# A change to a kernel

A Trainium2 kernel in Tile. Each change is traced through the code before it is run; then its result is given, and at the end why.

## The inputs

From the reference program:

~~~python
D_MODEL = 2048
BATCH = 1
SEQ = 256
DEPTH = 1
DEC_BATCH = 1
DEC_SEQ = 32
PAST_LEN = 256
CHUNK = 64
MIX_WIDTH = D_MODEL // 2
SB_HEADS = 8
SB_HEAD_DIM = MIX_WIDTH // SB_HEADS
SB_BLOCK = 128
LRU_WIDTH = MIX_WIDTH
LRU_BLOCKS = 8
LRU_BLOCK_DIM = LRU_WIDTH // LRU_BLOCKS
LRU_CONV = 4
LRU_C = 8.0
SSD_INNER = MIX_WIDTH
SSD_HEAD_DIM = 64
SSD_HEADS = SSD_INNER // SSD_HEAD_DIM
SSD_GROUPS = 2
SSD_STATE = 128
SSD_CONV = 4
SSD_CONV_DIM = SSD_INNER + 2 * SSD_GROUPS * SSD_STATE
N_BRANCH = 3
N_MEM = 256
XA_HEADS = 4
XA_HEAD_DIM = D_MODEL // XA_HEADS
D_FF = 5632
FFN_CONV = 3
NORM_EPS = 1e-6
IN_SIZES = (MIX_WIDTH, MIX_WIDTH, MIX_WIDTH, LRU_WIDTH, LRU_WIDTH, SSD_INNER, SSD_CONV_DIM, SSD_HEADS, N_BRANCH * D_MODEL)
IN_COLS = sum(IN_SIZES)
IN_SPLITS = tuple(int(s) for s in np.cumsum(IN_SIZES)[:-1])
kernel_name = 'hybrid_stickbreak_rglru_ssd_streaming_step'
~~~

The reference program's inputs, by name, type and shape:

~~~text
x_prompt: float32 [1, 256, 2048]
x_sample: float32 [1, 32, 2048]
mem_prompt: float32 [1, 256, 2048]
cache_sb_k: float32 [1, 1, 256, 8, 128]
cache_sb_v: float32 [1, 1, 256, 8, 128]
cache_mem_k: float32 [1, 1, 256, 4, 512]
cache_mem_v: float32 [1, 1, 256, 4, 512]
state_lru_conv: float32 [1, 1, 3, 1024]
state_lru_h: float32 [1, 1, 1024]
state_ssd_conv: float32 [1, 1, 3, 1536]
state_ssd: float32 [1, 1, 16, 64, 128]
state_ffn_conv: float32 [1, 1, 2, 11264]
norm_mix: float32 [1, 2048]
w_in: float32 [1, 2048, 13840]
lru_conv_w: float32 [1, 4, 1024]
lru_conv_b: float32 [1, 1024]
lru_wa: float32 [1, 8, 128, 128]
lru_ba: float32 [1, 1024]
lru_wx: float32 [1, 8, 128, 128]
lru_bx: float32 [1, 1024]
lru_lam: float32 [1, 1024]
ssd_conv_w: float32 [1, 4, 1536]
ssd_conv_b: float32 [1, 1536]
ssd_dt_bias: float32 [1, 16]
ssd_a_log: float32 [1, 16]
ssd_d: float32 [1, 16]
ssd_norm: float32 [1, 1024]
w_branch: float32 [1, 3, 1024, 2048]
w_out: float32 [1, 2048, 2048]
norm_xattn: float32 [1, 2048]
norm_mem: float32 [1, 2048]
w_xq: float32 [1, 2048, 2048]
w_xk: float32 [1, 2048, 2048]
w_xv: float32 [1, 2048, 2048]
w_xo: float32 [1, 2048, 2048]
norm_ffn: float32 [1, 2048]
w_up: float32 [1, 2048, 11264]
ffn_conv_w: float32 [1, 3, 11264]
ffn_conv_b: float32 [1, 11264]
w_down: float32 [1, 5632, 2048]
norm_final: float32 [2048]
~~~

## The kernel

This version passes the check below. Parts that the changes do not touch are left out, as marked.

~~~python
from contextlib import ExitStack
import concourse.bass as bass
import concourse.tile as tile
from concourse import mybir
from concourse._compat import with_exitstack
F32 = mybir.dt.float32
F32R = mybir.dt.float32r
F16 = mybir.dt.float16
BF16 = mybir.dt.bfloat16
I32 = mybir.dt.int32
AF = mybir.ActivationFunctionType
ALU = mybir.AluOpType
AX = mybir.AxisListType
P = 128
NP_ = 256
NS_ = 32
T = NP_ + NS_
D = 2048
KD = D // P
MIXK = 8
DFF = 5632
NFF = DFF // P
EPS = 1e-6
NEG = -1e30
LNEXP_SET = 6
_COLS = {}
# ... lines 27 to 35 left out
NPAR = _n
_OUTS = (
# ... lines 38 to 42 left out
RG_ENDS = (3, 7)
NRAW, NWH, NT, NU, NS, NSD = 5, 6, 55, 66, 13, 3
R_IN, R_UP = 9, 6
SLOT = 12
FED = 5
SCALE_BITS = (77 + 127) << 23
UNSCALE_BITS = (127 - 77) << 23
HALF_EXP = 0x7F800000
class Op:
    def __init__(self, n):
        self.h, self.l, self.inv = [None] * n, [None] * n, None
class Unit:
    def __init__(self, done, banks=1):
        self.done = done
        self.banks = banks
        self.ps = self.inv = self.inv2 = self.both = None
class Item:
    def __init__(self, mode, srcs, segs, op=None, more=0, needs=(), pre=None, group=None, run=None, both=False):
        self.mode, self.srcs, self.segs, self.op, self.more, self.both = mode, srcs, segs, op, more, both
        self.needs, self.pre, self.group, self.run = needs, pre, group, run
        self.n = sum(x.shape[1] for x in srcs)
        self.mms = 24 if mode != "s" and group else 3 * self.n // P
        self.raw = self.h = self.l = self.sq = self.scale = self.inv = None
class Group:
    def __init__(self, n):
        self.n, self.got, self.sq, self.scale, self.inv = n, 0, None, None, None
class Ready:
    def __init__(self, h, l, n):
        self.h, self.l, self.n = h, l, n
    def __call__(self):
        return self
    @property
    def over(self):
        return None not in self.h[:self.n] and None not in self.l[:self.n]
class Step:
    def __init__(self, gen):
        self.gen, self.over, self.wait = gen, False, 0
    def step(self):
        if self.wait:
            self.wait -= 1
        elif not self.over:
            try:
                self.wait = (next(self.gen) or 1) - 1
            except StopIteration:
                self.over = True
@with_exitstack
def encoder_step(ctx: ExitStack, tc: tile.TileContext, A):
    nc = tc.nc
    const = ctx.enter_context(tc.tile_pool(name="const", bufs=1))
    wr_p = ctx.enter_context(tc.tile_pool(name="wr", bufs=NRAW))
    wh_p = ctx.enter_context(tc.tile_pool(name="wh", bufs=NWH))
    t_p = ctx.enter_context(tc.tile_pool(name="t", bufs=NT))
    u_p = ctx.enter_context(tc.tile_pool(name="u", bufs=NU))
    s_p = ctx.enter_context(tc.tile_pool(name="s", bufs=NS))
    q_p = ctx.enter_context(tc.tile_pool(name="q", bufs=48))
    gsq_p = ctx.enter_context(tc.tile_pool(name="gsq", bufs=4))
    mm_p = ctx.enter_context(tc.tile_pool(name="mm", bufs=7 - NSD, space=bass.MemoryType.PSUM))
    z_p = ctx.enter_context(tc.tile_pool(name="z", bufs=1, space=bass.MemoryType.PSUM))
    sd_p = ctx.enter_context(tc.tile_pool(name="sd", bufs=NSD, space=bass.MemoryType.PSUM))
    count = [0]
    def nm(x):
        count[0] += 1
        return f"{x}{count[0]}"
    def tt(dtype=F32, name="t"):
        return t_p.tile([P, T], dtype, tag="t", name=nm(name))
    def ut(name):
        return u_p.tile([P, T], F16, tag="u", name=nm(name))
    def small(name, n=1, dtype=F32):
        return q_p.tile([P, n], dtype, tag="q", name=nm(name))
    def st(name="s", dtype=F32):
        return s_p.tile([P, 512], dtype, tag="s", name=nm(name))
    live = {"sd": 0, "mm": 0}
    def sd():
        live["sd"] += 1
        return sd_p.tile([P, 512], F32, tag="sd", name=nm("sd"))
    def room(n=1):
        while live["sd"] + n > NSD:
            yield
    def free(n=1):
        live["sd"] -= n
    V, G, PE = nc.vector, nc.gpsimd, nc.tensor
    def act(out, in_, f, **kw):
        return nc.scalar.activation(out, in_, f, **kw)
    def load_lnexp():
        return nc.scalar.add_instruction(mybir.InstLoadActFuncSet(
            name=nc.get_next_instruction_name(), act_func_set_id=LNEXP_SET, ins=[], outs=[],
            engine=mybir.EngineType.Activation))
    def mm3(out, a, ca, b, cb, start, stop):
        mm(out, a[0][:, ca], b[0][:, cb], start, False)
        mm(out, a[0][:, ca], b[1][:, cb], False, False)
        mm(out, a[1][:, ca], b[0][:, cb], False, stop)
    def log1p(out, e, u):
        V.tensor_scalar(u, e, 1.0, None, ALU.add)
        act(out, u, AF.Ln)
        stt(u, u, -1.0, e, ALU.add, ALU.subtract)
        V.tensor_tensor(out, out, u, ALU.subtract)
    def mm(out, lhsT, rhs, start, stop):
        PE.matmul(out, lhsT, rhs, start=start, stop=stop, skip_group_check=True)
    def stt(out, a, s, b, op0, op1):
        V.scalar_tensor_tensor(out, a, s, b, op0, op1)
    def load(dst, src):
        nc.sync.dma_start(dst, src)
    def f32(x):
        return x.bitcast(F32)
    gmix = const.tile([P, 16], F32, name="gmix")
    par = const.tile([P, NPAR], F32, name="par")
    def pc(name, i=0, n=1):
        o, _ = _COLS[name]
        return par[:, o + i:o + i + n]
    eps = const.tile([P, 1], F32, name="eps")
    one = const.tile([P, 1], F32, name="one")
    tiny = const.tile([P, 1], F32, name="tiny")
    ones = const.tile([P, P], F32, name="ones")
    nones = const.tile([P, P], F32, name="nones")
    ntri = const.tile([P, P], F32R, name="ntri")
    ident = const.tile([P, P], F32, name="ident")
    bones = const.tile([P, P], BF16, name="bones")
    junk = const.tile([P, 2048], BF16, name="junk")
# ... lines 161 to 171 left out
    def sum_squares(src, out, n):
        with nc.allow_low_precision(reason="the exponent of the sum is what counts"):
            act(junk[:, 0:n], src, AF.Square, accum_out=out)
    def total_mm(ps, sq, n):
        if n > 1:
            b = small("sum", 2, BF16)
            with nc.allow_low_precision(reason="the exponent of the sum is what counts"):
                V.tensor_reduce(b[:, 0:1], sq, AX.X, ALU.add)
            sq = b[:, 0:1]
        mm(ps[:, 0:1], bones, sq, True, True)
    def total_e(ps):
        e = small("e", 1, I32)
        V.tensor_scalar(e, ps[:, 0:1].bitcast(I32), 1, HALF_EXP, ALU.logical_shift_right, ALU.bitwise_and)
        return e
# ... lines 186 to 199 left out
    def scale_of(e, less=0):
        s = small("scale", 1, I32)
        act(s, e, AF.Copy, scale=-1.0, bias=float(SCALE_BITS - (less << 23)))
        return s.bitcast(F32)
    def unscale_of(e, more=0):
        s = small("inv", 1, I32)
        G.tensor_scalar(s, e, float(UNSCALE_BITS + (more << 23)), None, ALU.add)
        return s.bitcast(F32)
    def split_high16(y, n=T, scale=None):
        h = ut("h")
        if scale is None:
            act(h[:, 0:n], y, AF.Copy)
        else:
            act(h[:, 0:n], y, AF.Copy, scale=scale)
        return h
    def split_low16(h, y, n=T, scale=None):
        l = ut("l")
        if scale is None:
            V.tensor_sub(l[:, 0:n], y, h[:, 0:n])
        else:
            stt(l[:, 0:n], y, scale, h[:, 0:n], ALU.mult, ALU.subtract)
        return l
    def split_tiles(op, make, count, pace=1, n=T):
        late = []
        for i in range(0, count, pace):
            now = []
            for k in range(i, min(i + pace, count)):
                y, scale = make(k)
                now.append((k, y, scale, split_high16(y, n, scale)))
            for k, y, scale, h in late:
                op.l[k] = split_low16(h, y, n, scale)
# ... lines 231 to 236 left out
    def split_op(op, ys, sq, pace=1):
        e = yield from total(sq, len(ys))
        scale, op.inv = scale_of(e), unscale_of(e)
        yield
        yield from split_tiles(op, lambda i: (ys[i][:, 0:T], scale), len(ys), pace)
    items = []
    raw_at, sq_at, sc_at, split_at = [0], [0], [0], [0]
    def fetch_w():
        it = items[raw_at[0]]
        if it.pre:
            it.pre()
        it.raw = wr_p.tile([P, 2048], F32, tag="wr", name=nm("wr"))
        at = 0
        for x in it.srcs:
            w = x.shape[1]
            load(it.raw[:, at:at + w], x)
            at += w
        raw_at[0] += 1
    def square_w():
        it = items[sq_at[0]]
        sq_at[0] += 1
        if it.mode == "r" or (it.mode == "h" and it.group):
            return
        g = it.group
        if g and g.sq is None:
            g.sq = gsq_p.tile([P, 4], BF16, tag="gsq", name=nm("gsq"))
        it.sq = g.sq[:, g.got:g.got + 1] if g else small("sq", 2, BF16)[:, 0:1]
        sum_squares(it.raw[:, 0:it.n], it.sq, it.n)
        if g:
            g.got += 1
    def scale_mm(spare):
        it = items[sc_at[0]]
        sc_at[0] += 1
        g = it.group
        it.z = None
        if it.mode == "h" and not (g and g.scale is not None):
            it.z = spare if spare is not None else z_p.tile([P, 512], F32, tag="z", name=nm("z"))
            total_mm(it.z, g.sq if g else it.sq, g.n if g else 1)
        return it
    def scale_e(it):
        if it.z is not None:
            it.e = total_e(it.z)
    def scale_w(it):
        g = it.group
        if it.z is not None:
            it.scale, it.inv = scale_of(it.e), unscale_of(it.e, it.more)
            if g:
                g.scale, g.inv = it.scale, it.inv
        elif it.mode == "h":
            it.scale, it.inv = g.scale, g.inv
    def high_on_dve(i):
        if i < i_ssd or i_br[2] < i < i_xk - 10 or i_xq < i < i_ffn:
            return i % 2 == 0
        if i < i_br[2]:
            return i % 3 == 0
        if i < i_xk + 2:
            return False
        return i % 3 == 0
    def split_high():
# ... lines 296 to 298 left out
        if it.mode == "r":
            it.h = wh_p.tile([P, 1024], F32R, tag="wh", name=nm("wh"))
            act(it.h[:, 0:n], it.raw[:, 0:n], AF.Copy)
        elif it.mode == "h":
            it.h = wh_p.tile([P, 2048], F16, tag="wh", name=nm("wh"))
# ... lines 304 to 308 left out
    def split_low(it):
        n = it.n
        if it.mode == "r":
            it.l = wh_p.tile([P, 1024], F32R, tag="wh", name=nm("wl"))
            V.tensor_sub(it.l[:, 0:n], it.raw[:, 0:n], f32(it.h)[:, 0:n])
        elif it.mode == "h":
            it.l = wh_p.tile([P, 2048], F16, tag="wh", name=nm("wl"))
            stt(it.l[:, 0:n], it.raw[:, 0:n], it.scale, it.h[:, 0:n], ALU.mult, ALU.subtract)
        it.raw = None
    def split_w():
        split_low(split_high())
    def ahead(i, n):
        j = i
        while n and j < len(items) - 1:
            j += 1
            n -= items[j].mode != "s"
        return j + 1
    def stream(i):
        high = []
        def p0():
            for it in scales:
                scale_e(it)
            for it in scales:
                scale_w(it)
            scales.clear()
        def p1():
            while split_at[0] < ahead(i, 2):
                high.append(split_high())
        def p2():
            for it in high:
                split_low(it)
            while raw_at[0] < ahead(i, NRAW + 1):
                fetch_w()
            while sq_at[0] < ahead(i, 4):
                square_w()
        def p3():
            u, _, _, last = items[i].segs[-1]
            spare = u.ps[0][:, 400:401] if last and u.banks == 1 else None
            while sc_at[0] < ahead(i, 3):
                scales.append(scale_mm(spare))
        return p0, p1, p2, p3
    scales = []
    side = []
    def spawn(gen, first=False):
        s = Step(gen)
        if first:
            side.insert(0, s)
        else:
            side.append(s)
        return s
    def tick():
        for s in list(side):
            s.step()
            if s.over:
                side.remove(s)
    def finish(get):
        while not (get() and get().over):
            tick()
    def run_now(gen):
        for _ in gen:
            pass
    def products(it, inv):
        for u, go, first, last in it.segs:
            if first:
                while live["mm"] + u.banks > 7 - NSD:
                    tick()
                live["mm"] += u.banks
                u.ps = [mm_p.tile([P, 512], F32, tag="mm", name=nm("mm")) for _ in range(u.banks)]
# ... lines 377 to 383 left out
    def free_mm(u):
        live["mm"] -= u.banks
    def run_items(lo, hi):
        for i in range(lo, hi):
# ... lines 388 to 397 left out
            if it.run:
                it.run(inv)
            calls, at = products(it, inv), 0
            ns = 4 if it.group else max(1, round(it.mms / SLOT))
            for k in range(ns):
                while at < it.mms * (k + 1) // ns:
                    next(calls)
                    at += 1
                for p in parts[4 * k // ns:4 * (k + 1) // ns]:
                    p()
# ... lines 408 to 411 left out
        def go(it):
            ps = u.ps[0][:, 0:n]
            for k in range(nk):
                h, l = it.h[:, col + k * P:col + (k + 1) * P], it.l[:, col + k * P:col + (k + 1) * P]
                a, b = xh[k0 + k][:, 0:n], xl[k0 + k][:, 0:n]
                mm(ps, h, a, first and k == 0, False)
                yield
                mm(ps, h, b, False, False)
                yield
                mm(ps, l, a, False, last and k == nk - 1)
                yield
        return u, go, first, last
    def add_r(srcs, xh, xl, done, n=T, needs=(), pre=None):
        u = Unit(done)
        k0 = 0
        for c, x in enumerate(srcs):
            nk = x.shape[1] // P
            items.append(Item("r", [x], [still(u, xh, xl, n, k0, nk, 0, c == 0, c == len(srcs) - 1)],
                              needs=needs[c:c + 1], pre=pre if c == len(srcs) - 1 else None))
            k0 += nk
    def add_unit(srcs, op, done, n=T, needs=(), pre=None, more=0, both=False):
        u = Unit(done)
        nk = sum(x.shape[1] for x in srcs) // P
        items.append(Item("h", srcs, [still(u, op.h, op.l, n, 0, nk, 0, True, True)], op, more, needs, pre, both=both))
    def add_units(srcs, op, dones, n=T, needs=(), pre=None, more=0, run=None, both=True):
        segs, col = [], 0
        for x, done in zip(srcs, dones):
            segs.append(still(Unit(done), op.h, op.l, n, 0, x.shape[1] // P, col, True, True))
            col += x.shape[1]
        items.append(Item("h", srcs, segs, op, more, needs, pre, run=run, both=both))
    def ev(u, out, ts=slice(0, T)):
        ps = u.ps[0][:, ts]
        if u.inv is None:
            V.tensor_tensor(out, ps, S[:, ts], ALU.mult)
        else:
            V.tensor_scalar(out, ps, u.inv[:, 0:1], u.inv2[:, 0:1], ALU.mult, ALU.mult)
    def ev_add(u, h):
        stt(h, u.ps[0][:, 0:T], u.both[:, 0:1], h, ALU.mult, ALU.add)
    def norm_scale(sq, out, dim, n=T, more=()):
        yield from room()
        ps = sd()
        mm(ps[:, 0:n], ones, sq[:, 0:n], True, not more)
        for q in more:
            mm(ps[:, 0:n], ones, q[:, 0:n], False, q is more[-1])
        yield from norm_rest(ps, out, dim, n)
    def norm_rest(ps, out, dim, n=T):
        v, tmp = tt()[:, 0:n], tt()[:, 0:n]
        out = out[:, 0:n]
        V.tensor_scalar(v, ps[:, 0:n], 1.0 / dim, EPS, ALU.mult, ALU.add)
        act(out, ps[:, 0:n], AF.Ln, scale=1.0 / dim, bias=eps[:, 0:1])
        free()
        act(out, out, AF.Exp, scale=-0.5)
        yield
        V.tensor_tensor(tmp, out, out, ALU.mult)
        stt(tmp, tmp, -0.5, v, ALU.mult, ALU.mult)
        stt(out, tmp, 1.5, out, ALU.add, ALU.mult)
    def add_square(accum, src, first, n=T):
        if first:
            act(accum[:, 0:n], src, AF.Square)
        else:
            q = tt()
            act(q[:, 0:n], src, AF.Square)
            G.tensor_tensor(accum[:, 0:n], accum[:, 0:n], q[:, 0:n], ALU.add)
    def split_scaled(x, g, n=T):
        h, l = tt(F32R, "xh"), tt(F32R, "xl")
        act(h[:, 0:n], x, AF.Copy, scale=g)
        stt(l[:, 0:n], x, g, f32(h)[:, 0:n], ALU.mult, ALU.subtract)
        return h, l
    def split_plain(x, n=T):
        h, l = tt(F32R, "xh"), tt(F32R, "xl")
        act(h[:, 0:n], x, AF.Copy)
        V.tensor_sub(l[:, 0:n], x, f32(h)[:, 0:n])
        return h, l
    def split_wide(x):
        h, l = st("sh", F32R), st("sl", F32R)
        act(h, x, AF.Copy)
        V.tensor_sub(l, x, f32(h))
        return h, l
    S = const.tile([P, T], F32, name="S")
# ... lines 491 to 494 left out
    def branch_out(n, i, src, dst=None):
        if dst is not None:
            act(dst, src, AF.Copy)
        oy[n][i] = src if dst is None else dst
        sum_squares(src, osq[n][:, i:i + 1], T)
    sb = {}
    negm = st("negm")
    def make_sb_masks():
        G.memset(negm[:, 0:480], 0.0)
        for a, n, base in ((0, 256, 0), (320, 128, 0), (448, 32, 96)):
            G.affine_select(out=negm[:, a:a + n], in_=negm[:, a:a + n], pattern=[[1, n]], compare_op=ALU.is_gt,
                            fill=NEG, base=base, channel_multiplier=-1)
        G.affine_select(out=negm[:, 448:480], in_=negm[:, 448:480], pattern=[[0, 32]], compare_op=ALU.is_ge,
                        fill=NEG, base=-96, channel_multiplier=1)
        tri = tt()
        G.memset(tri[:, 0:P], -1.0)
        G.affine_select(out=tri[:, 0:P], in_=tri[:, 0:P], pattern=[[-1, P]], compare_op=ALU.is_ge, fill=0.0, base=0,
                        channel_multiplier=1)
        V.tensor_copy(ntri, tri[:, 0:P])
    def sb_evac(kind, h):
        def done(u):
            while "S" not in sb:
                yield
            x = tt(name=kind)
            ev(u, x[:, 0:T])
            free_mm(u)
            sb[kind, h] = x
            if kind != "q":
                load(A["kt" if kind == "k" else "vt"][h], x[:, 0:T])
            if kind == "v":
                sb["g", h] = spawn(sb_head(h))
            yield
        return done
    def sb_cache(h):
        def pre():
            kc, vc = tt(name="kc"), tt(name="vc")
            load(kc[:, 0:256], A["ckt"][h])
            load(vc[:, 0:256], A["cv"][h])
            sb["kc", h], sb["vc", h] = kc, vc
        return pre
    def sb_head(h):
        q, k, v = sb.pop(("q", h)), sb.pop(("k", h)), sb.pop(("v", h))
        kc, vc = sb.pop(("kc", h)), sb.pop(("vc", h))
        yield FED
        yield from room(2)
# ... lines 540 to 549 left out
        W = slice(0, 480)
# ... lines 551 to 588 left out
    def taps(name, i):
        n, w = {"lcw": (4, 8), "scw": (4, 12), "fcw": (3, 88)}[name]
        return pc(name, 0, n * w).rearrange("p (n i) -> p n i", i=w)[:, :, i]
    def make_hist(hist, w, s, b, n, k):
        w = pc(w, 0, n * k).rearrange("p (n i) -> p n i", i=k)
        s = pc(s, 0, (n - 1) * k).rearrange("p (i h) -> p i h", h=n - 1)
        tmp = tt()
        for t in range(n - 1):
            for d in range(t + 1, n):
                G.tensor_tensor(tmp[:, 0:k], w[:, n - 1 - d, :], s[:, :, n - 1 + t - d], ALU.mult)
                G.tensor_tensor(hist[:, :, t], tmp[:, 0:k], pc(b, 0, k) if d == t + 1 else hist[:, :, t], ALU.add)
# ... lines 600 to 628 left out
    def silu_half(ch):
        th = tt(name="th")
        act(th[:, 0:T], ch[:, 0:T], AF.Tanh)
        yield
        stt(ch[:, 0:T], th[:, 0:T], 1.0, ch[:, 0:T], ALU.add, ALU.mult)
    lcv = const.tile([P, 8, 2, 3], F32, name="lcv")
    lh = const.tile([P, 8, 2], F32, name="lh")
    lp_c = const.tile([P, 8], F32, name="lp_c")
    lp_m2c = const.tile([P, 8], F32, name="lp_m2c")
    lp_ba = const.tile([P, 8], F32, name="lp_ba")
    lp_bx = const.tile([P, 8], F32, name="lp_bx")
    rg = {}
    hist_l = const.tile([P, 8, 3], F32, name="hist_l")
    def make_rg_params():
        make_hist(hist_l, "lcw", "lcs", "lcb", 4, 8)
        lam = pc("lam", 0, 8)
        V.scalar_tensor_tensor(lp_c, lam, -1.0, lam, ALU.mult, ALU.min)
        act(lp_ba, lp_c, AF.Exp)
        log1p(lp_c, lp_ba, lp_bx)
        V.tensor_scalar(lp_m2c, lam, -1.0, 0.0, ALU.mult, ALU.max)
        V.tensor_add(lp_c, lp_c, lp_m2c)
        V.tensor_scalar(lp_m2c, lp_c, -4.0, None, ALU.mult)
        V.tensor_scalar(lp_c, lp_c, 2.0, None, ALU.mult)
        V.tensor_scalar(lp_ba, pc("lba", 0, 8), 0.5, None, ALU.mult)
        V.tensor_scalar(lp_bx, pc("lbx", 0, 8), 0.5, None, ALU.mult)
    def rg_lx(j):
        def done(u):
            rg["xc", j] = yield from conv(u, 4, taps("lcw", j), pc("lcb", j), hist_l[:, j], lcv[:, j])
        return done
    def rg_pre(j):
        def pre():
            w = tt(name="rgw")
            load(w[:, 0:256], A["lwax"][j])
            rg["w", j] = w
        return pre
    def rg_lg(j):
        def done(u):
            g, q = tt(name="lg"), tt()
            ev(u, g[:, 0:T])
            free_mm(u)
            yield
            act(q[:, 0:T], g[:, 0:T], AF.Square)
            yield
            V.tensor_scalar(q[:, 0:T], q[:, 0:T], 0.044715, 1.0, ALU.mult, ALU.add)
            V.tensor_tensor(q[:, 0:T], q[:, 0:T], g[:, 0:T], ALU.mult)
            rg["lg", j], rg["q", j] = g, q
            if j in RG_ENDS:
                rg["g", j] = spawn(rg_group(j))
        return done
    def rg_group(last):
        C = slice(0, T)
# ... lines 680 to 682 left out
        for j in js:
            xc, w = rg.pop(("xc", j)), rg.pop(("w", j))
            g, q = rg.pop(("lg", j)), rg.pop(("q", j))
            yield from room(2)
            rp, ip = sd(), sd()
# ... lines 688 to 729 left out
    scv = const.tile([P, 12, 2, 3], F32, name="scv")
    hist_s = const.tile([P, 12, 3], F32, name="hist_s")
    row16 = const.tile([P, 16], F32R, name="row16")
    pair8 = const.tile([P, 8], F32, name="pair8")
    par2 = const.tile([P, 2], F32, name="par2")
    side2 = const.tile([P, P], F32, name="side2")
    ss = {}
    def make_ssd_params():
# ... lines 738 to 740 left out
        a = const.tile([P, 1], F32, name="ssa")
# ... lines 742 to 756 left out
    def ssd_dt(u):
        x = tt(name="dt")
        ev(u, x[:, 0:T])
        free_mm(u)
        ss["gdt"] = spawn(ssd_dt_gen(x))
    def ssd_dt_gen(x):
        C = slice(0, T)
# ... lines 764 to 801 left out
        for i in range(2):
            d = tt(name="dxT")
            V.tensor_copy(d[:, 0:48].rearrange("p (j k e) -> p k j e", k=3, e=2),
                          ps[:, 48 + 48 * i:96 + 48 * i].rearrange("p (k j e) -> p k j e", k=3, e=2))
            dx.append(d)
        free()
        ch, cl = split_plain(cum[:, C])
# ... lines 809 to 821 left out
    def ssd_conv(i, then):
        def done(u):
            then((yield from conv(u, 4, taps("scw", i), pc("scb", i), hist_s[:, i], scv[:, i])))
        return done
    def ssd_b(g):
        def then(x):
            ss["B"] = x
        return then
    def ssd_c(g):
        def then(x):
            ss["gbc"] = spawn(ssd_bc_gen(g, ss.pop("B"), x))
        return then
    def ssd_bc_gen(g, b, c):
# ... lines 835 to 852 left out
    def ssd_x(j):
        def then(x):
            ss["x", j] = x
        return then
    def ssd_pre(j):
        def pre():
            h0, h0t = tt(name="h0"), tt(name="h0t")
            load(h0[:, 0:128], A["sh0"][j])
            load(h0t[:, 0:128], A["sh0t"][j])
            ss["h0", j], ss["h0t", j] = h0, h0t
        return pre
    def ssd_z(j):
        def done(u):
            z = tt(name="z")
            ev(u, z[:, 0:T])
            free_mm(u)
            ss["g", j] = spawn(ssd_pair(j, z, (ss["gdt"], ss["gbc"])))
        return done
    def ssd_pair(j, z, deps):
        for d in deps:
            while not d.over:
                yield
        C = slice(0, T)
        g = j // 4
        x = ss.pop(("x", j))
        h0, h0t = ss.pop(("h0", j)), ss.pop(("h0t", j))
        bt, cb, c = ss["bt", g], ss["cb", g], ss["c", g]
        cum, ct = ss["cum"], ss["cumT"]
# ... lines 881 to 889 left out
        for hh in range(2):
# ... lines 891 to 904 left out
            V.tensor_tensor(e[:, 0:416], e[:, 0:416], cb[:, 0:416], ALU.mult)
            ms.append(e)
        yield from room()
        xp = sd()
# ... lines 909 to 952 left out
        if j % 4 == 3:
            sc = tt(name="ssS")
            while not all(("yg", i) in ss for i in range(4 * g, 4 * g + 4)):
                yield
            yield FED
            yield from norm_scale(ss.pop(("acc", g)), sc, 512)
            yield
            for i in range(4 * g, 4 * g + 4):
                y = ss.pop(("yg", i))
                stt(y[:, C], y[:, C], pc("sgn", i), sc[:, C], ALU.mult, ALU.mult)
                yield
# ... lines 964 to 968 left out
    C = slice(0, T)
    def gate_evac(j):
        def done(u):
            g = tt(name="gate")
            act(g[:, C], u.ps[0][:, C], AF.Tanh, scale=u.both[:, 0:1])
            free_mm(u)
            gate[j] = g
            gate["n"] = gate.get("n", 0) + 1
            if gate["n"] == 3 * KD:
                gate["last gate"] = True
        return done
    def branch_evac(n, j):
        def done(u):
            g = gate.pop(j)
            if n == 0:
                merged[j] = g
# ... lines 985 to 1000 left out
    def x_again(j):
        def pre():
            xre[j] = tt(name="xre")
            load(xre[j][:, C], A["xt"][j])
        return pre
    def normed_later(j, h, key, name, op, parts=False):
# ... lines 1007 to 1020 left out
        if last:
            yield
            yield from norm_scale(norm.pop("acc"), S, D, more=[last])
            xa[key] = spawn(split_normed(op, [t[:, C] for t in hres], name, S))
    def out_evac(j):
        def done(u):
            h = xre.pop(j)
            ev_add(u, h[:, C])
            free_mm(u)
# ... lines 1030 to 1061 left out
    def gains(name, src):
        sq, g = small("gsum", 2, BF16), const.tile([P, 16], F32, name="s" + name)
        sum_squares(src, sq[:, 0:1], 16)
        e = yield from total(sq[:, 0:1], 1)
        s = scale_of(e, 6)
        V.tensor_scalar(g, src, s[:, 0:1], None, ALU.mult)
        gain[name] = (g, unscale_of(e, 6))
    def split_normed(op, xs, name, scale, n=T):
        while name not in gain:
            yield
        g, op.inv = gain[name]
        def make(i):
            y = tt()
            stt(y[:, 0:n], xs[i], g[:, i:i + 1], scale[:, 0:n], ALU.mult, ALU.mult)
            return y[:, 0:n], None
        yield from split_tiles(op, make, len(xs), 1, n)
# ... lines 1078 to 1080 left out
    Sm = const.tile([P, NP_], F32, name="Sm")
    def mem_gen():
        a = tt(name="macc")
        M = slice(0, NP_)
        def fetched(j):
            r = tt(name="mraw")
            load(r[:, M], A["memt"][j])
            return r
        raws = [fetched(j) for j in range(2)]
        yield 4
        for j in range(KD):
            if j + 2 < KD:
                raws.append(fetched(j + 2))
            add_square(a, raws[j][:, M], j == 0, NP_)
            raws[j] = None
# ... lines 1096 to 1101 left out
        for j in range(KD):
            if j + 2 < KD:
                raws.append(fetched(j + 2))
            r = raws[j]
            raws[j] = None
            while j == KD // 2 and "last gate" not in gate:
                yield
            stt(r[:, M], r[:, M], g[:, j:j + 1], Sm, ALU.mult, ALU.mult)
# ... lines 1110 to 1118 left out
    XS = 512 ** -0.5
    def xq_evac(j):
        def done(u):
            q = tt(name="qx")
            stt(q[:, C], u.ps[0][:, C], u.both, S, ALU.mult, ALU.mult)
            free_mm(u)
            qx[j] = q
        return done
    def mk_evac(j):
        def done(u):
            m = tt(name="mk")
            ev(u, m[:, 0:NP_], slice(0, NP_))
            free_mm(u)
            load(A["mk"][j], m[:, 0:NP_])
            xa["mk", j] = m
            if j % 4 == 3:
                xa["sc", j // 4] = spawn(score_gen(j // 4))
        return done
    def mv_evac(h):
        def done(u):
            while h and not (("av", h - 1) in xa and xa["av", h - 1].over):
                yield
            for i, ps in enumerate(u.ps):
                m = st("mv")
                act(m, ps, AF.Copy, scale=u.both[:, 0:1])
                load(A["mv"][h, i], m)
                yield
                xa["mv", h, i] = split_wide(m)
            free_mm(u)
            xa["av", h] = spawn(av_gen(h))
# ... lines 1149 to 1162 left out
    def sample_gen():
        while qx[0] is None:
            yield
        def fetch(h):
            out = []
            for i in range(2):
                k = st("cmk")
                load(k, A["cmkt"][h, i])
                out.append(k)
            return out
        nxt = fetch(0)
        tp = None
        for h in range(4):
            ck = nxt
            while qx[4 * h + 3] is None:
                yield
            yield FED
# ... lines 1180 to 1195 left out
        for mt in range(2):
            PE.transpose(sp[:, mt * 128:(mt + 1) * 128], s1[:, mt * 128:(mt + 1) * 128], ident)
        yield
        yield from softmax_rows(sp, e, 1)
        yield FED
        yield from room()
        pp = sd()
        for mt in range(2):
            PE.transpose(pp[:, mt * 128:(mt + 1) * 128], e[:, mt * 128:(mt + 1) * 128], ident)
        yield
        act(s1[:, 0:256], pp[:, 0:256], AF.Copy)
        free()
        xa["ps"] = s1
    def score_gen(h):
        while qx[4 * h + 3] is None or (h and ("av", h - 1) not in xa):
            yield
        qs, ks = [], []
        for k in range(4):
            qs.append(split_plain(qx[4 * h + k][:, 0:256], 256))
            yield
            ks.append(split_plain(xa.pop(("mk", 4 * h + k))[:, 0:NP_], NP_))
            yield
        yield FED
        yield from room()
        sp = sd()
        for lt in range(2):
            for k in range(4):
                mm3(sp[:, lt * 256:(lt + 1) * 256], qs[k], slice(lt * 128, (lt + 1) * 128),
                    ks[k], slice(0, 256), k == 0, k == 3)
            yield
        qs = ks = None
        e = st("prob")
        yield from softmax_rows(sp, e, 2)
        yield FED
        yield from room()
        pp = sd()
        for mt in range(2):
            for lt in range(2):
                PE.transpose(pp[:, mt * 256 + lt * 128:mt * 256 + lt * 128 + 128],
                             e[:, lt * 256 + mt * 128:lt * 256 + mt * 128 + 128], ident)
        yield
        xa["pt", h] = split_wide(pp)
        free()
    def av_gen(h):
        for d in [xa["sc", h], xa["smp"]] + ([xa["av", h - 1]] if h % 2 else []):
            while not d.over:
                yield
        pt, psm = xa.pop(("pt", h)), xa["ps"]
        mv = [xa.pop(("mv", h, i)) for i in range(2)]
        cv = [st("cmv") for _ in range(2)]
        for i in range(2):
            load(cv[i], A["cmv"][h, i])
        yield 3
        for dt in range(4):
            yield from room()
            op = sd()
            d = slice(dt * 128, dt * 128 + 128)
            for mt in range(2):
                mm3(op[:, 0:256], mv[mt], d, pt, slice(mt * 256, (mt + 1) * 256), mt == 0, mt == 1)
            for mt in range(2):
                mm(op[:, 256:288], cv[mt][:, d], psm[:, mt * 128 + h * 32:mt * 128 + h * 32 + 32], mt == 0, mt == 1)
            yield
            i = 4 * h + dt
            oxy[i] = tt(name="ox")
            act(oxy[i][:, C], op[:, C], AF.Copy)
            sum_squares(op[:, C], oxsq[i // 8][:, i % 8:i % 8 + 1], T)
            free()
            yield
        if h % 2:
            yield from split_op(op_ox[h // 2], oxy[4 * h - 4:4 * h + 4], oxsq[h // 2])
    def xo_evac(j, half):
        def done(u):
            h = hres[j]
            ev_add(u, h[:, C])
            free_mm(u)
            if half == 0:
                return
            yield
            yield from normed_later(j, h[:, C], "f", "g_ffn", op_f, True)
        return done
    fcv = const.tile([P, 2 * NFF, 2, 2], F32, name="fcv")
    hist_f = const.tile([P, 2 * NFF, 2], F32, name="hist_f")
    ff = {}
    blocks = [(b * 8, min(8, NFF - b * 8)) for b in range((NFF + 7) // 8)]
    op_fa = [Op(n) for _, n in blocks]
    fay, fsq = [None] * NFF, {}
    def make_ffn_params():
        for c in [pc("fcw", i * 88, NFF) for i in range(3)] + [pc("fcb", 0, NFF)]:
            G.tensor_scalar(c, c, 0.5, 1.0, ALU.mult, ALU.mult)
        make_hist(hist_f, "fcw", "fcs", "fcb", 3, 2 * NFF)
    def ffn_conv(u, i):
        return conv(u, 3, taps("fcw", i), pc("fcb", i), hist_f[:, i], fcv[:, i])
    def up_g(j):
        def done(u):
            x = yield from ffn_conv(u, j)
            yield
            th = tt()
            act(th[:, C], x[:, C], AF.Tanh)
            yield
            stt(x[:, C], th[:, C], 1.0, x[:, C], ALU.add, ALU.mult)
            ff[j] = x
        return done
    def up_v(j):
        def done(u):
            x = yield from ffn_conv(u, NFF + j)
            g = ff.pop(j)
            V.tensor_tensor(g[:, C], g[:, C], x[:, C], ALU.mult)
            yield
            b = j // 8
            j0, n = blocks[b]
            if j == j0:
                fsq[b] = small("fsq", n, BF16)
            sum_squares(g[:, C], fsq[b][:, j - j0:j - j0 + 1], T)
            fay[j] = g
            if j == j0 + n - 1:
                yield
                ff["g", b].gen = split_op(op_fa[b], fay[j0:j0 + n], fsq[b])
                side.append(ff["g", b])
        return done
    YGROUPS = ((0, 1), (1, 2), (2, 4), (4, 7), (7, 10), (10, 13), (13, 16))
    def ytiles(j):
        return next(g for g in YGROUPS if g[0] <= j < g[1])
    def down_evac(j, last):
        def done(u):
            h = hres[j]
            ev_add(u, h[:, C])
            free_mm(u)
            if not last:
                return
            if j == 0:
                norm["acc"] = tt(name="acc")
            if j == KD - 1:
                norm["last"] = tt()
                act(norm["last"][:, C], h[:, C], AF.Square)
            else:
                add_square(norm["acc"], h[:, C], j == 0)
            y0, y1 = ytiles(j)
            if j == y0:
                norm["y"] = wr_p.tile([P, 1024], F32, tag="wr", name=nm("y")) if y1 - y0 > 1 else tt(name="y")
            y = norm["y"][:, (j - y0) * T:(j - y0 + 1) * T]
            act(y, h[:, C], AF.Copy, scale=pc("g_fin", j))
            hres[j] = (norm["y"], y)
        return done
    win = lambda i: [A["w_in"][i, c] for c in range(2)]
    two = lambda name, j: [A[name][j, c] for c in range(2)]
    n_in = [0]
    def w_in(i, done, pre=None, more=0, both=False):
        n_in[0] += 1
        if n_in[0] <= R_IN:
            srcs = win(i)
            if n_in[0] <= 3:
                srcs = [srcs[0][:, 0:512], srcs[0][:, 512:1024], srcs[1]]
            add_r(srcs, xh, xl, done, pre=pre)
        else:
            add_unit(win(i), op_x, done, pre=pre, more=more, both=both, needs=[lambda: xa.get("x")] if n_in[0] == R_IN + 1 else ())
    for h in range(8):
        for n, kind in enumerate("qkv"):
            w_in(8 * n + h, sb_evac(kind, h), pre=sb_cache(h) if kind == "v" else None)
    items[0:9] = [items[i] for i in (0, 3, 1, 4, 6, 7, 2, 5, 8)]
    i_rg = len(items)
    for j in range(8):
        w_in(24 + j, rg_lx(j), pre=rg_pre(j))
        w_in(32 + j, rg_lg(j))
    heavy = items[i_rg:]
    del items[i_rg:]
    def split_branch(n, gens):
        def go():
            for g in gens:
                while not (g() and g().over):
                    yield
            yield from split_op(op_o[n], oy[n], osq[n])
        return spawn(go())
    def gates(n, js):
        for i in js:
            w_in(61 + 16 * n + i, gate_evac(i), more=-1, both=True)
    def branch_phase(n):
        if n == 2:
            gates(n, range(KD))
        for j in range(0, KD, 2):
            if n < 2:
                gates(n, (j, j + 1))
            add_units([A["w_br"][n, i, 0] for i in (j, j + 1)], op_o[n], [branch_evac(n, i) for i in (j, j + 1)],
                      needs=[lambda: xa.get(("o", n))] if j == 0 else ())
    at = len(items)
    w_in(60, ssd_dt)
    for g in range(2):
        w_in(56 + g, ssd_conv(8 + g, ssd_b(g)))
        w_in(58 + g, ssd_conv(10 + g, ssd_c(g)))
        for j in range(4 * g, 4 * g + 4):
            w_in(48 + j, ssd_conv(j, ssd_x(j)), pre=ssd_pre(j))
            w_in(40 + j, ssd_z(j))
    heavy += items[at:]
    del items[at:]
    branch_phase(0)
    branch_phase(1)
    light = items[at:]
    del items[at:]
    lead = 8
    i_ssd = at + 32 - lead
    first_br1 = light[24]
    items += heavy[:lead]
    del heavy[:lead]
    while heavy or light:
        for part in (heavy, light):
            if part:
                items.append(part.pop(0))
    i_br = [at, items.index(first_br1), len(items)]
    branch_phase(2)
    def xk(js):
        for j in js:
            add_unit(two("w_xk", j), op_mem, mk_evac(j), n=NP_, needs=[lambda: mem_step.get("g")] if j == 0 else ())
    def mv_mm(u, k0, first, last):
        def go(it):
            for k in range(4):
                for mt, ps in enumerate(u.ps):
                    a, b = [x[k0 + k][:, mt * 128:(mt + 1) * 128] for x in (op_mem.h, op_mem.l)]
                    h, l = it.h[:, k * 512:(k + 1) * 512], it.l[:, k * 512:(k + 1) * 512]
                    mm(ps, a, h, first and k == 0, False)
                    yield
                    mm(ps, a, l, False, False)
                    yield
                    mm(ps, b, h, False, last and k == 3)
                    yield
        return u, go, first, last
    def xv(h):
        u = Unit(mv_evac(h), 2)
        for c in range(4):
            items.append(Item("h", [A["w_xv"][h, 2 * c + i] for i in range(2)], [mv_mm(u, 4 * c, c == 0, c == 3)],
                              op_mem, group=groups[h], both=c == 3))
    groups = [Group(4) for _ in range(4)]
    i_xk = len(items)
    xk(range(0, 6))
    i_out = len(items)
    for j in range(KD):
        add_unit(two("w_out", j), op_m, out_evac(j), pre=x_again(j), more=-1, both=True,
                 needs=[lambda: xa.get("m")] if j == 0 else ())
    xk(range(6, 8))
    xv(0)
    i_xq = len(items)
    for j in range(KD):
        add_unit(two("w_xq", j), op_h, xq_evac(j), needs=[lambda: xa.get("h")] if j == 0 else (), both=True)
    first = [items[i] for i in (i_rg, i_ssd, i_xk, i_xq)]
    first_br = [items[i] for i in i_br]
    at = 60
    for h in range(4):
        for c in range(4):
            items.insert(at, Item("s", [A["w_xv"][h, 2 * c + i] for i in range(2)], (), group=groups[h]))
            at += 4
    i_rg, i_ssd, i_xk, i_xq = [items.index(x) for x in first]
    i_br = [items.index(x) for x in first_br]
    i_mem = len(items)
    mem_step = {}
    for h in range(1, 4):
        if h > 1:
            xk(range(4 * h, 4 * h + 4))
        xv(h)
    i_xo = len(items)
    def xo(js, half, needs=()):
        add_units([A["w_xo"][j, half] for j in js], op_ox[half], [xo_evac(j, half) for j in js], needs=needs)
    av = lambda h: [lambda: xa.get(("av", h))]
    for half in range(2):
        for j in range(0, KD, 2):
            xo((j, j + 1), half, av(2 * half + 1) if j == 0 else ())
    def up(b):
        j0, n = blocks[b]
        for j in range(j0, j0 + n):
            for i, done in ((j, up_g(j)), (NFF + j, up_v(j))):
                if 2 * j < R_UP:
                    add_r(two("w_up", i), hh_, hl_, done, needs=[Ready(hh_, hl_, 8 * c + 8) for c in range(2)])
                else:
                    add_unit(two("w_up", i), op_f, done, needs=[lambda: xa.get("f")] if 2 * j == R_UP and i == j else ())
    def down(b):
        n = blocks[b][1]
        w = 16 // n
        for j in range(0, KD, w):
            js = range(j, j + w)
            add_units([A["w_dn"][i, b] if n == 8 else A["w_dl"][i] for i in js], op_fa[b],
                      [down_evac(i, b == len(blocks) - 1) for i in js], needs=[lambda: ff["g", b]] if j == 0 else ())
    i_ffn = len(items)
    up(0)
    for b in range(1, len(blocks)):
        up(b)
        down(b - 1)
    i_last = len(items)
    down(len(blocks) - 1)
    def fetch_x(ks):
        for k in ks:
            load(xin[k][:, C], A["xt"][k])
    def split_x(ks):
        for k in ks:
            xh[k], xl[k] = split_scaled(xin[k][:, C], gmix[:, k:k + 1])
    E = mybir.EngineType
    ctx.enter_context(tc.manual_schedule(engines={E.PE, E.Activation, E.DVE, E.Pool}))
    load_lnexp()
    for b in range(len(blocks)):
        ff["g", b] = Step(None)
    fetch_w()
    load(gmix, A["par"][:, 0:16])
    fetch_x(range(0, 4))
    fetch_w()
    fetch_x(range(4, 6))
    fetch_w()
    fetch_x(range(6, 8))
    fetch_w()
    fetch_w()
    fetch_x(range(8, 16))
    load(par, A["par"])
    sq_at[0] = sc_at[0] = 4
    split_w()
    split_x(range(0, 4))
    split_w()
    split_x(range(4, 6))
    split_w()
    split_x(range(6, 8))
    split_w()
    make_sb_masks()
    run_items(0, 2)
    split_x(range(8, 12))
    run_items(2, 4)
    split_x(range(12, 16))
    acc2 = tt(name="acc")
    for k in range(KD):
        if k in (4, 8):
            run_items(k // 4 + 3, k // 4 + 4)
        q = (acc, acc2)[k] if k < 2 else tt()
        act(q[:, C], xin[k][:, C], AF.Square)
        if k > 1:
            a = (acc, acc2)[k % 2]
            (G, V)[k % 2].tensor_tensor(a[:, C], a[:, C], q[:, C], ALU.add)
    spawn(gains("g_mix", gmix))
    def first_norm(a, b):
        yield 2
        yield from norm_scale(a, S, D, more=[b])
        sb["S"] = True
    spawn(first_norm(acc, acc2), True)
    acc2 = None
    run_items(6, 8)
    xs = [t[:, C] for t in xin]
    xa["x"] = spawn(split_normed(op_x, xs, "g_mix", S))
    xin = xs = None
    run_items(8, i_rg - 8)
    make_rg_params()
    xa["o", 0] = split_branch(0, [lambda h=h: sb.get(("g", h)) for h in range(8)])
    run_items(i_rg - 8, i_ssd - 8)
    make_ssd_params()
    for n in ("g_x", "g_mem", "g_ffn"):
        spawn(gains(n, pc(n, 0, 16)))
    run_items(i_ssd - 8, i_br[1] - 20)
    xa["o", 1] = split_branch(1, [lambda j=j: rg.get(("g", j)) for j in RG_ENDS])
    run_items(i_br[1] - 20, i_br[2])
    xa["o", 2] = split_branch(2, [lambda j=j: ss.get(("g", j)) for j in range(8)])
    mem_step["g"] = spawn(mem_gen())
    run_items(i_br[2], i_xk)
    def merged_split():
        while gate.get("merged", 0) < KD:
            yield
        yield from split_op(op_m, merged, msq, 2)
    xa["m"] = spawn(merged_split())
    run_items(i_xk, i_xq)
    xa["smp"] = spawn(sample_gen())
    make_ffn_params()
    run_items(i_xq, i_last)
    while side:
        tick()
    load_lnexp()
    run_items(i_last, len(items))
    while side:
        tick()
    load(A["lcv"], lcv)
    load(A["lh"], lh)
    load(A["scv"], scv)
    load(A["fcv"], fcv)
    run_now(norm_scale(norm.pop("acc"), S, D, more=[norm.pop("last")]))
    for j in range(KD):
        V.tensor_tensor(hres[j][1], hres[j][1], S, ALU.mult)
        j0, j1 = ytiles(j)
        if j + 1 == j1:
            load(A["y"][j0:j + 1].rearrange("j p t -> p j t"),
                 hres[j][0][:, 0:(j + 1 - j0) * T].rearrange("p (j t) -> p j t", t=T))
def kernel(**inputs):
    import numpy as _np
    import concourse.bacc as _bacc
    import concourse.tile as _tile
    from concourse import mybir as _mybir
    from concourse.bass_utils import run_bass_kernel_spmd as _run
    x = {k: _np.asarray(v) for k, v in inputs.items()}
    f = _np.float32
    def tiles(w):
        k, m = w.shape
        return w.reshape(k // 1024, 8, 128, m // 128, 128).transpose(3, 0, 2, 1, 4).reshape(m // 128, k // 1024, 128, 1024)
    def feat(v):
        v = v.reshape(-1, v.shape[-1])
        return v.reshape(v.shape[0], -1, 128).transpose(2, 1, 0)
    def cols(v):
        v = v.reshape(-1, v.shape[-1])
        return v.reshape(v.shape[0], -1, 128).transpose(2, 0, 1).reshape(128, -1)
    def head_pad(v):
        out = _np.zeros((128, 1), f)
        out[0:16, 0] = v.reshape(-1)
        return out
    w_in = x["w_in"][0]
    dt_pad = _np.zeros((D, 128), f)
# ... lines 1598 to 1636 left out
    A = {}
    for name, a in arrays.items():
        A[name] = nc.dram_tensor(f"in_{name}", a.shape, _mybir.dt.from_np(a.dtype), kind="ExternalInput").ap()
    for name, shape in _OUTS:
        A[name] = nc.dram_tensor(f"out_{name}", shape, F32, kind="ExternalOutput").ap()
# ... lines 1642 to 1648 left out
    def conv(v):
        n = v.shape[1]
        return [v[:, :, g].transpose(2, 1, 0).reshape(-1, n * 128) for g in range(2)]
# ... lines 1652 to 1655 left out
    def out(v):
        return _np.ascontiguousarray(v)
# ... lines 1658 to 1669 left out
~~~

## The check

Each version is built for the chip and then run in the instruction-level simulator with its race detector on. The run must end, and the outputs must be finite and agree with the reference within bounds. A version can fail by a data race, a semaphore race, a deadlock, NaN or inf, wrong values, a read of memory that it has not written, or a refusal by the build. The simulator fills memory that was never written with NaN and refuses most reads of bytes that still belong to an earlier tile. Tile gives a tile its slot at its first write; tiles of one tag take their slots in the order in which the code first writes them, while other ready work may be reordered; a deadlock over slots is found when the kernel is built.

## Change 1, to the kernel above

~~~diff
--- before.py
+++ after.py
@@ -1393,8 +1393,14 @@
     lead = 8
     i_ssd = at + 32 - lead
     first_br1 = light[24]
-    items += heavy[:lead]
-    del heavy[:lead]
+    early = items[at - 2 * lead + 2:]
+    del items[at - 2 * lead + 2:]
+    while early:
+        items += early[:2]
+        del early[:2]
+        items.append(heavy.pop(0))
+    items += heavy[:4]
+    del heavy[:4]
     while heavy or light:
         for part in (heavy, light):
             if part:
~~~

### Trace

1. The diff has one hunk, in the item ordering.
 - `items += heavy[:lead]` and its `del` go; eight heavy items no longer follow the stick-breaking items as a block.
 - `early = items[at - 2 * lead + 2:]` and the `del` cut a tail off the list.
 - The `while early` loop puts back two early items, then `heavy.pop(0)`.
 - `items += heavy[:4]` and its `del` append four more.
 No tile shape, pool or semaphore is named. What changes is the position of items, and so the order of `done` callbacks, "wr"/"wh" tiles and "t" tiles.

2. Count of the list before the hunk. `R_IN` is 9. Calls 1 to 3 of `w_in` give three sources each (9 items), calls 4 to 9 two each (12), so heads 0 to 2 fill 0..20. Heads 3 to 7 give 15 single items, 21..35. Hence `i_rg` = 36 and, after `heavy` is cut away, `at` = 36. `heavy` has 16 RG-LRU items, then 1 + 2 * 10 = 21 SSD items, 37 in all. `light` has 2 * 24 = 48.

3. The loop by hand. The cut is at 36 - 16 + 2 = 22, so `early` holds 14 items, 22..35 (k of head 3 up to v of head 7).
 - First trip: k3 and v3 at 22, 23; heavy[0], `rg_lx(0)`, at 24.
 - Second trip: 25, 26; `rg_lg(0)` at 27.
 - Middle trip (fourth): 31, 32; heavy[3] at 33.
 - Last trip (seventh): 40, 41; heavy[6] at 42.
 No item is lost. heavy[7..10] take 43..46; heavy[11] is at 47, light[0] at 48.

4. Do the index constants still name what they did? Previously heavy[16], `ssd_dt`, stood at 44 + 2 * 8 = 60, which is `i_ssd` = 36 + 32 - 8. Now it stands at 47 + 2 * 5 = 57, and items[60] is light[6]. `i_rg` stays 36 and now names an early item (fifth trip: 34, 35, then heavy[4] at 36, so heavy[4] exactly). It is therefore no longer the first RG item. The inserts of "s" items begin at 60, so `items.index` leaves `i_rg` at 36 and makes `i_ssd` 61.

5. Is SSD hurt by that? `make_ssd_params()` is called after `run_items(i_rg - 8, i_ssd - 8)`, which ends before item 53. `ssd_dt` at 57 is later, so its parameters are still traced first. This place closes.

6. Are the RG parameters still traced first? The calls read `run_items(8, i_rg - 8)`, then `make_rg_params()`. The first covers 8..27. By step 3 it now contains item 24, `rg_lx(0)`, and item 27, `rg_lg(0)`. Earlier the first RG item was 36, eight after the call.

7. Who writes what `rg_lx(0)` reads? Its callback is `yield from conv(u, 4, taps("lcw", j), pc("lcb", j), hist_l[:, j], lcv[:, j])`. `taps` and `pc` read `par`, loaded at the start by `load(par, A["par"])`. `hist_l` is a const tile whose only printed writer is `make_hist(hist_l, "lcw", "lcs", "lcb", 4, 8)` inside `make_rg_params`. That call comes after item 27.

8. Can the callback wait long enough? Item 24 has 16 K-tiles, 48 matmuls, so `ns` = round(48/12) = 4 parts; items 25, 26 and 27 follow with four parts each inside the same `run_items`. The body of `conv`, the launch of `done` and the ticks in `run_items` are left out. In the printed code nothing marks the parameters as ready (no key like `sb["S"]` is set by `make_rg_params`), so a guard keyed on it has no visible source. The scale S exists already, since `xa["x"]` splitting needs it. With three further items of ticks, the convolution of channel block 0 should take in its history before the writer is traced.

9. Would the dependency tracking order it anyway? It follows trace order: a read traced before the write is at most a write-after-read for the later `make_hist`. `hist_l` would be read with no first write, hence no slot or unwritten bytes. The engine queue cannot turn the later Pool write into the producer.

10. `rg_lg(0)` only evacuates and forms its polynomial; `rg_group` starts at j = 3 (item 43), past `make_rg_params`, so `lp_c` and the others are safe. Slot pressure in "t" grows because RG results live beside heads 3 to 7; the total cannot be formed from the printed lines.

11. Weighing: the read of `hist_l` ahead of its only printed writer follows from list arithmetic and does not depend on the schedule. NaN spreading from it, or a slot deadlock, ranks behind. The forecast is a failure by reading memory not yet written, with hidden `conv` timing as the remaining doubt.

Verdict before the run: it reads memory that it has not written, or goes out of bounds (chance of passing: 6 in 100).

### Result

The version read memory that it had not written, or went out of bounds.

~~~text
RuntimeError: Attempt to read data for sbuf tensor hist_l_137 (id: 45) accessed memory that's uninitialized
~~~

## Trying a fix

Step 7 found this fault: `hist_l_137` in the message is the const tile `hist_l`, read by `rg_lx(0)` at item 24 before `make_rg_params` writes it. The writer must be traced before that read; the item's twelve-item lead over `i_rg` fixes the place.

~~~diff
--- before.py
+++ after.py
@@ -1540,6 +1540,7 @@
     xa["x"] = spawn(split_normed(op_x, xs, "g_mix", S))
     xin = xs = None
-    run_items(8, i_rg - 8)
+    run_items(8, i_rg - 12)
     make_rg_params()
+    run_items(i_rg - 12, i_rg - 8)
     xa["o", 0] = split_branch(0, [lambda h=h: sb.get(("g", h)) for h in range(8)])
     run_items(i_rg - 8, i_ssd - 8)
~~~

With `i_rg` 36 the call now precedes item 24, so `hist_l` and the gate parameters are traced before any RG-LRU callback. The moved `make_hist` needs one "t" slot, and items 21 onward already need the finished x split, so space should exist there. The SSD parameters still precede item 57. The main doubt is a slot deadlock in "t": RG tiles now live beside heads 3 to 7, and the left-out bodies prevent a total. Chance of passing: 70 in 100.

The patched version passed the check.

The run confirms that tracing `make_rg_params()` just before item 24 cures the fault, and that the "t" slots suffice; the patched version was not run on a chip. The new item order stays whole. The call loses its eight-item lead over the first RG-LRU item. The writer has only to be traced before the first read of `hist_l`, which comes in the callback of item 24; a place before the whole item is sure to be early enough, though the left-out lines hide how much later it could stand. `i_ssd` could be mended too: it is 61 after the inserts while `ssd_dt` stands at 57, so `make_ssd_params()`, called after item 52, leads it by four items, which is still enough.

## Why change 1 failed

The rule is that of the dependency tracking, as in step 9: the order in which the code traces instructions decides which instruction produces for which, so a writer traced later cannot feed an earlier read. Before the change, the first RG item stood eight past the call.

A chip would be harmed too (not run): the convolution of channel block 0 would take whatever bytes lie in the history tile, and no wait could make the later write arrive first.

The trace in hindsight. The decisive work was step 6, which set `run_items(8, i_rg - 8)` against item 24, with step 7 naming the only printed writer. Steps 3, 6 and 7 hold. Step 4 has one false phrase: `i_rg` does not name an early item but heavy[4], which is `rg_lx(2)`, as its own bracket says; its numbers hold. Recounted and confirmed: 36 items before `heavy`, 14 in `early`, heavy[0] at 24, heavy[1] at 27, heavy[4] at 36, `ssd_dt` at 57, and an `i_ssd` of 60 that becomes 61.

Step 8 rested on the left-out body of `conv` and on the ticks in `run_items`; the message settles that the read does come before the write. Step 10 left slot pressure in "t" open; the patched version, with the same item order, passed, so that order builds without a slot deadlock. It also keeps the shifted `ssd_dt`, which step 5 closed.

To carry over. When list items are reordered in a kernel whose set-up calls are timed by index constants, recompute each constant and confirm that every set-up call is still traced before the first read of its tiles, in the callback of a moved item or of any other.
